# A change to a kernel

A Trainium2 kernel in Tile. Each change is traced through the code before it is run; then its result is given, and at the end why.

## The inputs

From the reference program:

~~~python
D_MODEL = 1024
BATCH = 1
SEQ = 256
DEPTH = 1
POOL_WINDOWS = (2, 4, 8, 16)
N_POOL_GROUPS = len(POOL_WINDOWS)
POOL_GROUP_DIM = D_MODEL // 8
POOL_WIDTH = N_POOL_GROUPS * POOL_GROUP_DIM
SSD_WIDTH = D_MODEL
SSD_HEAD_DIM = 64
SSD_HEADS = SSD_WIDTH // SSD_HEAD_DIM
SSD_GROUPS = 2
HEADS_PER_GROUP = SSD_HEADS // SSD_GROUPS
SSD_STATE = 128
SSD_CONV = 4
SSD_CHUNK = 128
CONV_DIM = SSD_WIDTH + 2 * SSD_GROUPS * SSD_STATE
MIX_WIDTH = POOL_WIDTH + SSD_WIDTH
IN_PROJ_DIM = POOL_WIDTH + SSD_WIDTH + CONV_DIM + SSD_HEADS
PEER_HEADS = 8
PEER_TOPK = 16
N_KEYS = 128
N_EXPERTS = N_KEYS * N_KEYS
D_KEY = 256
PEER_BLOCK = 128
N_MOD = 6
EPS = 1e-6
CHUNK = 64
LRU_WIDTH = D_MODEL
LRU_HEADS = 8
LRU_HEAD_DIM = LRU_WIDTH // LRU_HEADS
LRU_CONV = 4
LRU_C = 8.0
CONV_WIDTH = D_MODEL
CONV_GROUPS = 8
CONV_K = 3
N_BRANCHES = 2
IN_COLS = 2 * LRU_WIDTH + 3 * CONV_WIDTH + N_BRANCHES * D_MODEL
PEER_NKEYS = 128
PEER_N = PEER_NKEYS * PEER_NKEYS
PEER_DKEY = 256
def setup_inputs(seed=0):
    out = dict(first_inputs(seed))
    for name, value in second_inputs(seed + 1).items():
        if name != "x":
            out[name + "_2"] = value
    return out
def setup_inputs(seed=0):
    import zlib
    import numpy as np
    out = dict(_drawn_inputs(seed))
    spreads = {}
    factors = {'norm_mix': 2.856,
     'norm_ffn': 3.074,
     'pool_b': 3.633,
     'conv_b': 3.037,
     'ssd_norm': 3.465,
     'conv_a_b_2': 2.71,
     'b_a_2': 41.267,
     'b_x_2': 28.609,
     'final_g_2': 23.828,
     'd_skip': 19.202}
    for name, (base, spread) in spreads.items():
        noise = np.random.default_rng([zlib.crc32(name.encode()), seed]).standard_normal(out[name].shape)
        drawn = base * np.exp(spread * noise) if base else spread * noise
        out[name] = __import__('jax').numpy.asarray(drawn.astype(out[name].dtype))
    for name, factor in factors.items():
        out[name] = (out[name] * factor).astype(out[name].dtype)
    return out
~~~

## The kernel

This version passes the check below. Parts that the changes do not touch are left out, as marked.

~~~python
import numpy as _np
import concourse.bass as bass
import concourse.bacc as _bacc
import concourse.tile as _tile
from concourse import mybir as _mybir
from concourse.bass_utils import run_bass_kernel_spmd as _run
F32 = _mybir.dt.float32
F32R = _mybir.dt.float32r
F16 = _mybir.dt.float16
I32 = _mybir.dt.int32
U32 = _mybir.dt.uint32
AF = _mybir.ActivationFunctionType
ALU = _mybir.AluOpType
AX = _mybir.AxisListType
PSUM = bass.MemoryType.PSUM
T = 256
D = 1024
KT = 8
NK = 128
# ... lines 20 to 30 stand in the diff
UP = 32768.0
RAW = 3
PREP = 2
NEG = -3.0e38
_VECS = [("c", 8), ("b_ada", 48), ("norm_mix", 8), ("norm_ffn", 8), ("pool_b", 4), ("pool_scale", 4),
         ("conv_w", 48), ("conv_b", 12), ("ssd_norm", 8), ("d_skip", 8), ("norm_final", 8),
         ("norm1", 8), ("conv_a_w", 32), ("conv_a_b", 8), ("b_a", 8), ("b_x", 8), ("lam", 8),
         ("conv_b_w", 24), ("norm2", 8), ("final", 8)]
_VOFF = {}
_n = 0
for _k, _w in _VECS:
    _VOFF[_k] = (_n, _w)
    _n += _w
NV = _n
class Net:
    def __init__(self, tc, a, out):
        self.tc, self.nc, self.a, self.out = tc, tc.nc, a, out
        self.items = []
        self.fetched = self.prepped = self.taken = 0
    def v(self, name, j=0, n=1):
        o, w = _VOFF[name]
        return self.vecs[:, o + j:o + j + n]
    def sbuf(self, name, bufs=1, side="left"):
        return self.tc.tile_pool(name=name, bufs=bufs, side=side, reuse_waits="tile")
    def psum(self, name, bufs):
        return self.tc.tile_pool(name=name, bufs=bufs, space=PSUM, reuse_waits="tile")
    def plan(self, key, index, eng=None, spare=False):
        self.items.append([key, index, eng, None, spare])
    def fetch_to(self, n):
        while self.fetched < min(n, len(self.items)):
            it = self.items[self.fetched]
            it[3] = self.stream.tile([128, KT, 128], F32, name="raw", bufs=RAW)
            self.nc.sync.dma_start(it[3], self.a[it[0]][it[1]])
            self.fetched += 1
    def high(self, n):
        it = self.items[n]
        if isinstance(it[3], tuple):
            return
        self.fetch_to(n + 1)
        if it[4]:
            hi, lo = self.extra
        else:
            hi = self.stream.tile([128, KT, 128], F32R, name="whi", bufs=3)
            lo = self.stream.tile([128, KT, 128], F32R, name="wlo", bufs=3)
        self.nc.scalar.copy(hi, it[3])
        it[3] = it[3], hi, lo
    def low(self, n):
        it = self.items[n]
        if len(it[3]) == 3:
            raw, hi, lo = it[3]
            (self.nc.gpsimd if it[2] == "pool" else self.nc.vector).tensor_sub(lo, raw, hi.bitcast(F32))
            it[3] = hi, lo
    def prep_to(self, n):
        while self.prepped < min(n, len(self.items)):
            self.high(self.prepped)
            self.low(self.prepped)
            self.prepped += 1
            self.fetch_to(self.prepped + RAW)
    def take(self, key, index, prep=PREP):
        n = self.taken
        it = self.items[n]
        assert it[:2] == [key, index], (it[:2], key, index)
        self.prep_to(n + prep + 1)
        self.taken += 1
        return it[3]
    def split(self, hi, lo, src):
        self.nc.scalar.copy(hi, src)
        self.nc.vector.tensor_sub(lo, src, hi.bitcast(F32))
    def product_steps(self, ps, key, index, xh, xl, clear=True, prep=PREP):
        nc = self.nc
        hi, lo = self.take(key, index, prep)
        for k in range(KT):
            nc.tensor.matmul(ps, hi[:, k], xh[:, k], start=k == 0 and clear, stop=False, skip_group_check=True)
            nc.tensor.matmul(ps, hi[:, k], xl[:, k], start=False, stop=False, skip_group_check=True)
            nc.tensor.matmul(ps, lo[:, k], xh[:, k], start=False, stop=k == KT - 1, skip_group_check=True)
            yield
    def product(self, ps, *args, **kw):
        for _ in self.product_steps(ps, *args, **kw):
            pass
        return ps
    def proj(self, key, index, xh, xl):
        return self.product(self.pp.tile([128, T], F32, name="mm"), key, index, xh, xl)
    def pair(self, ps, steps, xh, xl, prep=PREP):
        gens = [self.product_steps(ps[n], *steps[n], xh, xl, prep=prep - n) for n in range(2)]
        for k in range(KT):
            for g in gens:
                next(g)
            yield
        for g in gens:
            next(g, None)
    def rsqrt(self, y, v, t):
# ... lines 122 to 125 left out
        for _ in range(3):
# ... lines 127 to 149 left out
        ps = self.pm.tile([128, T], F32, name="sm")
        self.nc.tensor.matmul(ps, self.ones, dg.rearrange("p c t -> p (c t)"), start=True, stop=True)
        return ps
    def row(self, ps):
        self.nc.scalar.copy(self.rrow, ps)
        return self.rrow
    def square(self, x):
        sq = self.sqs.pop(0)
        self.sqs.append(sq)
# ... lines 159 to 161 left out
        self.acc_sq = (self.pm.tile([128, 2, w.shape[2]], F32, name="sm"), w)
        return self.acc_sq[0]
    def add_sum(self, sq, k):
        ps, w = self.acc_sq
# ... lines 166 to 174 left out
    def total_sum(self):
        ps = self.pm.tile([128, 2, 1], F32, name="sm")
# ... lines 177 to 179 left out
        self.sqs.append(self.total)
        return ps
    def norm_steps(self, x, r, g, shift, wk):
        nc = self.nc
        ts = {}
        for k in range(KT + 1):
            if k < KT:
                t = wk.tile([128, T], F32, name="nt", bufs=3)
                nc.vector.scalar_tensor_tensor(t, x[:, k], g[:, k:k + 1], r, op0=ALU.mult, op1=ALU.mult)
                if shift is None:
                    nc.scalar.copy(self.hh[:, k], t)
                else:
                    nc.scalar.activation(self.hh[:, k], t, AF.Identity, bias=shift[:, k:k + 1])
                ts[k] = t
            if k > 0:
                t, k = ts.pop(k - 1), k - 1
                if shift is not None:
                    nc.vector.scalar_tensor_tensor(self.hl[:, k], t, shift[:, k:k + 1], self.hh[:, k].bitcast(F32),
                                                   op0=ALU.add, op1=ALU.subtract)
                else:
                    nc.vector.tensor_sub(self.hl[:, k], t, self.hh[:, k].bitcast(F32))
            yield
    def lead_in(self, ps, steps, sums, n, at, then):
        both = self.pair(ps[:2], steps[:2], self.gh, self.gl)
        sums = sums()
        for _ in range(at):
# ... lines 206 to 209 left out
        for _ in both:
            pass
        for j in (2, 3):
            for k, _ in enumerate(self.product_steps(ps[j], *steps[j], self.gh, self.gl)):
# ... lines 214 to 225 left out
    def lead_split(self, k, g):
# ... lines 227 to 231 left out
        if k < KT:
            nc.scalar.mul(self.gh[:, k, :T], self.x[:, k], g[:, k:k + 1])
# ... lines 234 to 237 left out
    def silu_c(self, th):
        nc = self.nc
        nc.scalar.activation(th, self.crow, AF.Tanh, scale=0.5)
        nc.scalar.mul(self.crow, self.crow, 0.5)
# ... lines 242 to 245 left out
    def ada(self, j, pool=False):
        w = self.aw.pop(j)
# ... lines 248 to 255 left out
    def log1p_exp(self, out, e, shape, pool):
# ... lines 257 to 265 left out
        yield
        for d in (15, 13, 11, 9, 7, 5, 3):
            nc.vector.scalar_tensor_tensor(p, p, 1.0 / d, z2, op0=ALU.add, op1=ALU.mult)
            if d % 6 == 3:
                yield
        nc.vector.scalar_tensor_tensor(p, p, 1.0, z, op0=ALU.add, op1=ALU.mult)
        nc.vector.tensor_scalar(out, p, 2.0, None, op0=ALU.mult)
    def softplus(self, out, x, shape, pool):
        nc = self.nc
        m = pool.tile(shape, F32, name="sm", bufs=1)
# ... lines 276 to 278 left out
        yield
        yield from self.log1p_exp(m, e, shape, pool)
        nc.vector.scalar_tensor_tensor(out, x, 0.0, m, op0=ALU.max, op1=ALU.add)
    def conv(self, out, src, n, w, name, f, bias=None):
# ... lines 283 to 286 left out
        nc.scalar.activation(out, src, AF.Identity, scale=col(n - 1), bias=0.0 if bias is None else bias)
# ... lines 288 to 291 left out
    def plan_mixer1(self):
        for n, i in enumerate(self.M1):
# ... lines 294 to 298 left out
    def mixer1(self, constants):
        tc, nc, a = self.tc, self.nc, self.a
        with self.sbuf("m1") as m1, self.sbuf("w1", 2) as wk, self.psum("q1", 3) as self.pp, self.psum("p1", 3) as px:
# ... lines 302 to 307 left out
            with self.sbuf("early") as self.ap:
# ... lines 309 to 311 left out
                def load(n):
                    for _ in range(n):
                        if todo:
                            self.ada_load(todo.pop(0))
# ... lines 316 to 324 left out
                for b in range(2):
# ... lines 326 to 329 left out
                    nc.scalar.copy(self.crow[:, 512 * b:512 * b + 512], pc.rearrange("p a b -> p (a b)"))
# ... lines 331 to 336 left out
                def scaled(k):
# ... lines 338 to 342 left out
                    if k < 6:
                        nc.scalar.activation(self.hh[:, k], xs[:, k], AF.Identity, scale=g[:, k:k + 1],
                                             bias=m[:, k:k + 1])
                        nc.scalar.activation(h[k], xs[:, k], AF.Identity, scale=g[:, k:k + 1], bias=m[:, k:k + 1])
                    else:
                        nc.vector.tensor_scalar(h[k], xs[:, k], g[:, k:k + 1], m[:, k:k + 1], op0=ALU.mult,
                                                op1=ALU.add)
                        nc.scalar.copy(self.hh[:, k], h[k])
                def rest(k):
                    nc.vector.tensor_sub(self.hl[:, k], h.pop(k), self.hh[:, k].bitcast(F32))
# ... lines 353 to 356 left out
                first = [self.pp.tile([128, T], F32, name="mm") for _ in range(2)]
                both = self.pair(first, [("w_in", i) for i in self.M1[:2]], self.hh, self.hl, prep=1)
                for f in range(KT):
                    self.add_sum(self.square(self.x[:, f]), f)
                for k in range(KT):
# ... lines 362 to 379 left out
                    for f in rests.get(k, ()):
                        rest(f)
                    if k == 6:
                        for _ in range(5):
                            next(both)
                self.prep_to(3)
                for _ in both:
# ... lines 387 to 419 left out
            def time_steps(pd):
                dtr = m1.tile([16, T], F32, name="dtr")
                nc.scalar.copy(dtr, pd[:16])
                yield
                pt = px.tile([128, 2, 16], F32, name="aux")
                for c in range(2):
                    nc.tensor.transpose(pt[:, c], dtr[:, c * 128:c * 128 + 128], self.ident[:16, :16])
                dtx = m1.tile([128, 2, 16], F32, name="dtx")
                nc.vector.tensor_add(dtx, pt, v16[:, None, :16].to_broadcast([128, 2, 16]))
                yield from self.softplus(dtT, dtx, [128, 2, 16], m1)
                da = m1.tile([128, 2, 16], F32, name="da")
                nc.vector.tensor_mul(da, dtT, aneg[:, None, :].to_broadcast([128, 2, 16]))
                yield
                yield
# ... lines 434 to 439 left out
                nc.scalar.copy(asT, pb[:, :2])
                nc.scalar.copy(ah, pa.rearrange("p c t -> p (c t)"))
                yield
# ... lines 443 to 445 left out
                yield
            def b_rows():
# ... lines 448 to 450 left out
                nc.scalar.copy(Bt, pb)
            def scores():
                pc = px.tile([128, 2, 2, 128], F32, name="aux")
                for gi in range(2):
                    for c in range(2):
                        s = slice(c * 128, c * 128 + 128)
                        nc.tensor.matmul(pc[:, gi, c], bc[:, gi, s], bc[:, 2 + gi, s], start=True, stop=True)
                post.append(lambda: nc.vector.tensor_mul(
                    cbt.rearrange("p g c t -> p (g c) t"), pc.rearrange("p g c t -> p (g c) t"),
                    U[:, None, :].to_broadcast([128, 4, 128])))
            def steps_in(q):
                for c in range(2):
                    pt = px.tile([128, 4, 128], F32, name="aux")
                    for j in range(4):
                        nc.tensor.transpose(pt[:, j], xs[:, 4 * q + j, c * 128:c * 128 + 128], self.ident)
                    def scaled(c=c, pt=pt):
                        nc.vector.tensor_mul(xdt[:, c, 8 * q:8 * q + 8],
                                             pt.rearrange("p a (b e) -> p (a b) e", e=64),
                                             dtT[:, c, 8 * q:8 * q + 8, None].to_broadcast([128, 8, 64]))
                    post.append(scaled)
            xes = []
            def states_in(gi):
# ... lines 473 to 475 left out
                xes.append(xe)
            def states(gi):
                ph = px.tile([128, 512], F32, name="aux")
                nc.tensor.matmul(ph, Bt[:, gi], xes.pop().rearrange("p a b -> p (a b)"), start=True, stop=True)
                nc.scalar.copy(hT[:, gi], ph)
            mts, ces = {}, {}
            def decays(p):
# ... lines 483 to 489 left out
                for j in range(2):
                    for c in range(2):
                        nc.scalar.activation(mt[:, j, c], pr[:, j, c * 128:c * 128 + 128], AF.Relu, scale=-1.0,
                                             bias=asT[:, c, 2 * p + j:2 * p + j + 1])
# ... lines 494 to 500 left out
                post.append(scaled)
            def outputs(p):
                gi = p // 4
                py = px.tile([128, T], F32, name="aux")
                mt, ce = mts.pop(p), ces.pop(p)
                for b in range(2):
                    h = 2 * p + b
                    q = slice(64 * b, 64 * b + 64)
# ... lines 509 to 514 left out
                def gated():
                    y = wk.tile([128, T], F32, name="yo", bufs=4)
                    nc.vector.scalar_tensor_tensor(y, xs[:, p], self.v("d_skip", p), py, op0=ALU.mult, op1=ALU.add)
                    nc.vector.scalar_tensor_tensor(y, y, 0.5, zs.pop(p), op0=ALU.mult, op1=ALU.mult)
                    def parts():
                        self.add_square(y, p)
                        gn = self.v("ssd_norm", p)
                        nc.scalar.mul(yh[:, 4 + p], y, gn)
                        post.append(lambda: nc.vector.scalar_tensor_tensor(
                            yl[:, 4 + p], y, gn, yh[:, 4 + p].bitcast(F32), op0=ALU.mult, op1=ALU.subtract))
                    post.append(parts)
                post.append(gated)
            wins = (2, 4, 8, 16)
            pooled = []
            def pool_in(i, ps):
# ... lines 530 to 532 left out
                nc.scalar.copy(u[:, 16:], ps)
# ... lines 534 to 542 left out
                pooled.append((i, mx))
            def pool_out():
                gi, mx = pooled.pop(0)
# ... lines 546 to 550 left out
                def parts():
                    nc.scalar.copy(yh[:, gi], t)
                    post.append(lambda: nc.vector.tensor_sub(yl[:, gi], t, yh[:, gi].bitcast(F32)))
                post.append(parts)
            def evac(i, ps):
                if i >= 12:
                    acc = wk.tile([128, T], F32, name="cva", bufs=3)
                    self.conv(acc, ps, 4, hcw, "conv_w", i - 12, bias=hcw[:, 48 + i - 12:49 + i - 12])
                    dst = xs[:, i - 12] if i < 20 else bc[:, i - 20]
                    def silu():
                        th = wk.tile([128, T], F32, name="th")
                        nc.scalar.activation(th, acc, AF.Tanh)
                        post.append(lambda: nc.vector.scalar_tensor_tensor(dst, th, 1.0, acc, op0=ALU.add,
                                                                           op1=ALU.mult))
                    post.append(silu)
                elif i < 4:
                    pool_in(i, ps)
                else:
# ... lines 569 to 571 left out
                    post.append(lambda: nc.vector.scalar_tensor_tensor(zs[i - 4], th, 1.0, ps, op0=ALU.add,
                                                                       op1=ALU.mult))
            late = list(range(16, 28)) + list(range(32, 36)) + [j for k in range(28, 32) for j in (k, 8 + k)]
            lates = list(late)
            def load(n):
                for _ in range(n):
                    if late:
                        self.ada_load(late.pop(0))
# ... lines 580 to 588 left out
            times = time_steps(first[0])
            next(times)
            evac(self.M1[1], first[1])
            for n, i in list(enumerate(self.M1))[2:]:
                ps = self.proj("w_in", i, self.hh, self.hl)
                if n == 3:
                    load(2)
                if n < 13:
# ... lines 597 to 600 left out
                    self.high(self.prepped)
                    next(times, None)
                else:
                    catch_up()
                    self.high(self.prepped)
# ... lines 606 to 615 left out
                if n >= 5:
                    self.ada(lates.pop(0), n in (22, 24))
# ... lines 618 to 620 left out
            def out(f):
                q = ps[f] = self.pp.tile([128, 2, T], F32, name="mm")
                self.product(q[:, 0], "w_outs", f, yh[:, 4:], yl[:, 4:])
# ... lines 624 to 632 left out
            def residual(f):
# ... lines 634 to 639 left out
                def parts():
                    self.add_square(self.x[:, f], f)
                    nc.scalar.mul(self.gh[:, f, :T], self.x[:, f], self.g1[:, f:f + 1])
                    post.append(lambda: nc.vector.scalar_tensor_tensor(
                        self.gl[:, f, :T], self.x[:, f], self.g1[:, f:f + 1], self.gh[:, f, :T].bitcast(F32),
                        op0=ALU.mult, op1=ALU.subtract))
                post.append(parts)
            nf1 = m1.tile([128, KT], F32, name="nf1")
            def modulation(k, n):
                ks = slice(k, k + n)
# ... lines 650 to 653 left out
                nc.scalar.copy(self.gh[:, ks, T:], sh)
                nc.vector.tensor_sub(self.gl[:, ks, T:], sh, self.gh[:, ks, T:].bitcast(F32))
            def ada():
                self.ada(lates.pop(0))
# ... lines 658 to 661 left out
            for _ in range(KT - 2):
# ... lines 663 to 667 left out
            for _ in two:
# ... lines 669 to 694 left out
    def plan_mixer2(self):
        for n, i in enumerate(self.M2):
# ... lines 697 to 699 left out
    def mixer2(self, sums, g):
        tc, nc, a = self.tc, self.nc, self.a
        with self.sbuf("m2") as m2, self.sbuf("w2", 2) as wk, self.psum("q2", 4) as self.pp, \
# ... lines 703 to 712 left out
            def p(i):
                return self.proj("w_in2", i, self.hh, self.hl)
            lead = [px.tile([128, T], F32, name="aux") for _ in range(2)]
            lead += [self.pp.tile([128, T], F32, name="mm") for _ in range(2)]
            r, row = self.lead_in(lead, [("w_in2", 8 + f) for f in range(4)], sums, 1, 4, (2, 4))
            norm = self.norm_steps(self.x, row, g, None, wk)
            for _ in range(3):
                next(norm)
            two = [self.pp.tile([128, T], F32, name="mm") for _ in range(2)]
            for k, _ in enumerate(self.pair(two, [("w_in2", 12), ("w_in2", 13)], self.hh, self.hl, prep=1)):
# ... lines 723 to 739 left out
            def gates(f):
# ... lines 741 to 744 left out
                nc.scalar.activation(tr, pr[:, 0], AF.Tanh, scale=0.5, bias=hb[:, f:f + 1])
                nc.scalar.activation(ti, pr[:, 1], AF.Tanh, scale=0.5, bias=hb[:, 8 + f:9 + f])
                nc.scalar.activation(al[:, f], tr, AF.Exp, scale=nsp[:, f:f + 1], bias=nsp[:, f:f + 1])
                nc.scalar.activation(th[:, f], tr, AF.Tanh, scale=sp[:, f:f + 1], bias=sp[:, f:f + 1])
# ... lines 749 to 751 left out
            for f in range(8):
                self.conv(xc[:, f], p(f), 4, self.v("conv_a_w", 0, 32), "conv_a_w", f, bias=self.v("conv_a_b", f))
# ... lines 754 to 760 left out
            for f in range(8):
                vb, cv = w(), w()
                nc.scalar.copy(vb, p(16 + f))
                if f == 0:
                    gates(7)
                    self.high(self.prepped)
# ... lines 767 to 782 left out
            for f in range(8):
# ... lines 784 to 786 left out
                if f < 7:
                    self.high(self.prepped)
# ... lines 789 to 792 left out
    def top16(self, srcs, vals, idxs, pool, n):
# ... lines 794 to 801 left out
        def first():
            eight(srcs, slice(0, 8))
            for c in two:
                reps.append(pool.tile([128, n], F32, name=f"rep{n}", bufs=2))
                nc.vector.match_replace(out=reps[c], in_to_replace=vals[c][:, 0:8], in_values=srcs[c], imm_value=NEG)
        yield first
        yield lambda: eight(reps, slice(8, 16))
    def decode(self, rt, I, P, K, h):
# ... lines 810 to 813 left out
            nc.vector.tensor_copy(kf.rearrange("p a n -> p n a"), I[:, 2 * h:2 * h + 2].rearrange("p s c a -> p (s c) a"))
            pi = rt.tile([128, 2, 2, 16], I32, name="pi", bufs=2)
            nc.vector.tensor_scalar(pi[:, 0], P[:, :, h].bitcast(I32), 4, None, op0=ALU.arith_shift_right)
            nc.vector.tensor_scalar(pi[:, 1], P[:, :, h].bitcast(I32), 15, None, op0=ALU.bitwise_and)
            pf = rt.tile([128, 16, 4], F16, name="pf", bufs=2)
            nc.vector.tensor_copy(pf.rearrange("p j n -> p n j"), pi.rearrange("p s c j -> p (s c) j"))
            nc.vector.tensor_tensor(oh, pf[:, :, None, :].to_broadcast([128, 16, 16, 4]),
                                    self.iota4[:, None].to_broadcast([128, 16, 16, 4]), op=ALU.is_equal)
        yield positions
        yield lambda: nc.vector.tensor_mul(oh, oh, kf[:, None, :, :].to_broadcast([128, 16, 16, 4]))
        yield lambda: nc.vector.tensor_reduce(K.rearrange("p s c h j -> p (s c) h j")[:, :, h],
                                              oh.rearrange("p j a n -> p n j a"), op=ALU.add, axis=AX.X)
    def softmax(self, rt, G, B):
        nc = self.nc
        def powers():
            nc.vector.tensor_tensor(G, B, B[:, :, 0:1].to_broadcast([128, 16, 16]), op=ALU.subtract)
            nc.scalar.activation(G, G, AF.Exp)
        def shares():
            s = rt.tile([128, 16, 1], F32, name="gs")
            nc.vector.tensor_reduce(s, G, op=ALU.add, axis=AX.X)
            nc.vector.reciprocal(s, s)
            nc.vector.tensor_mul(G, G, s.to_broadcast([128, 16, 16]))
        return powers, shares
    def peer_steps(self):
        out = [("lead", 0), ("lead", 1), ("lead", 2), ("lead", 3), ("q", 4), ("S", 0)]
        done = 1
        for j in range(5, 16):
            for _ in range(2):
                out.append(("S", done))
                done += 1
            out.append(("q", j))
        while done < N0:
            out.append(("S", done))
            done += 1
        out.append(("keys", 0))
        while done < N1:
            out.append(("E", done))
            done += 1
        for r in range(RING + HELD):
            out.append(("R" if r < RING else "H", done, r))
            done += 1
        out.append(("gate", 0))
        for n in range(NK):
            if done < NK:
                out.append(("S", done))
                done += 1
            out.append(("U", n))
        return out
    def plan_peer(self, wq, down, up):
        early, late = 2, False
        for st in self.peer_steps():
            if st[0] in ("q", "lead"):
                self.plan(wq, st[1], eng=None,
                          spare=st == ("lead", 1))
            elif st[0] in "SERH":
                self.plan(down, st[1], eng=None)
                if late:
                    early = max(early - 1, 0)
            elif st[0] == "gate":
                late = True
            elif st[0] == "U":
                self.plan(up, st[1], eng=None)
                early = max(early - 1, 0)
    def peer(self, wq, keys, down, up, gelu, g, shift, before, finish):
        tc, nc, a = self.tc, self.nc, self.a
        steps = self.peer_steps()
        with self.sbuf("pk") as pk, self.psum("ps", 2) as self.pp, self.psum("pacc", 1) as pacc, \
                tc.tile_pool(name="xd", bufs=1, space=bass.MemoryType.DRAM) as xd:
            kI = pk.tile([128, T // 2, 2, 2], F16, name="kI")
            kI2 = pk.tile([128, T], F32, name="kI2")
            kG = pk.tile([128, T // 2, 2, 2], F16, name="kG")
            acc = [pacc.tile([128, 2, 256], F32, name=f"acc{i}") for i in (2, 3, 0, 1)]
            acc = acc[2:] + acc[:2]
            def S(i):
                return self.proj(down, i, self.hh, self.hl)
            with self.sbuf("rt") as rt:
                kt = rt.tile([128, 16, 128], F32, name="keys")
                V = rt.tile([128, 16, 2, 16], F32, name="V")
                I = rt.tile([128, 16, 2, 16], U32, name="I")
                B = rt.tile([128, 2, 8, 16], F32, name="B")
                P = rt.tile([128, 2, 8, 16], U32, name="P")
                K = rt.tile([128, 2, 2, 8, 16], F32, name="K")
                q = {}
                def query(j, ps):
                    q[j] = rt.tile([128, T], F32, name="qT", bufs=6)
                    nc.scalar.copy(q[j], ps)
                def score(j):
                    ps = self.pm.tile([128, 2, 128], F32, name="sm")
                    for c in range(2):
                        nc.tensor.matmul(ps[:, c], q[j][:, c * 128:c * 128 + 128], kt[:, j], start=True, stop=True)
                    sc = rt.tile([128, 2, 128], F32, name="sc", bufs=3)
                    nc.scalar.copy(sc, ps)
                    two = range(2)
                    work.extend((.9, fn) for fn in self.top16(
                        [sc[:, c] for c in two], [V[:, j, c] for c in two], [I[:, j, c] for c in two], rt, 128))
                    if j % 2:
                        h = j // 2
                        cand = [rt.tile([128, 16, 16], F32, name="cand", bufs=2) for _ in two]
                        def pairs():
                            for c in two:
                                nc.vector.tensor_add(cand[c], V[:, j - 1, c, :, None].to_broadcast([128, 16, 16]),
                                                     V[:, j, c, None, :].to_broadcast([128, 16, 16]))
                        work.append((.7, pairs))
                        work.extend((1.7, fn) for fn in self.top16(
                            [cand[c].rearrange("p a b -> p (a b)") for c in two], [B[:, c, h] for c in two],
                            [P[:, c, h] for c in two], rt, 256))
                        work.extend((1.3, fn) for fn in self.decode(rt, I, P, K, h))
                        if j == 15:
                            powers, shares = self.softmax(rt, G.rearrange("p c h a -> p (c h) a"),
                                                          B.rearrange("p c h a -> p (c h) a"))
                            work.insert(len(work) - 2, (.4, powers))
                            work.insert(len(work) - 1, (.5, shares))
                W = self.gh.shape[2]
                lead = [acc[j].rearrange("p b t -> p (b t)")[:, :W] for j in range(4)]
                def sums():
                    for _ in range(5):
                        yield
                    self.summed = self.total_sum()
                _, row = self.lead_in(lead, [(wq, j) for j in range(4)], sums, 0, 6, (3, 1))
                nc.sync.dma_start(kt, a[keys])
                norm = self.norm_steps(self.x, row, g, shift, rt)
                next(norm)
                next(norm)
                two = [self.pp.tile([128, T], F32, name="mm") for _ in range(2)]
                for _ in self.pair(two, [(wq, 4), (down, 0)], self.hh, self.hl):
                    next(norm, None)
                query(4, two[0])
                self.prep_to(self.taken + 2)
                for j in range(4):
                    q[j] = rt.tile([128, T], F32, name="qT", bufs=6)
                    nc.vector.tensor_mul(q[j], lead[j][:, :T], row)
                self.close_lead()
                x1 = self.sbuf("x1", side="right")
                X1 = x1.__enter__().tile([128, N1, T], F32, name="X1")
                nc.scalar.activation(X1[:, 0], two[1], gelu)
                if shift is not None:
                    qs = rt.tile([128, 4], F32, name="qs")
                    for j in range(4):
                        nc.scalar.copy(qs[:, j:j + 1], lead[j][:, T:T + 1])
                        nc.scalar.activation(q[j], q[j], AF.Identity, bias=qs[:, j:j + 1])
                xk = xd.tile([128, KT, T], F32, name="xk")
                nc.gpsimd.dma_start(xk, self.x)
                work = []
                scored = 0
                n = 6
                G = rt.tile([128, 2, 8, 16], F32, name="G")
                def keys_in():
                    yield
                    for c in range(2):
                        cs, qs = slice(c * 128, c * 128 + 128), slice(c * 64, c * 64 + 64)
                        pt = self.pm.tile([128, 3, 128], F32, name="sm")
                        pairs = pt.rearrange("p i (q t) -> p i q t", t=2)
                        for i, src in enumerate((K[:, 0, c], K[:, 1, c], G[:, c])):
                            nc.tensor.transpose(pt[:, i], src.rearrange("p a b -> p (a b)"), self.ident)
                        nc.scalar.copy(kI[:, qs].rearrange("p q k t -> p k q t"), pairs[:, :2])
                        nc.scalar.mul(kG[:, qs, 0], pairs[:, 2], UP)
                        nc.scalar.copy(kI2[:, cs], pt[:, 1])
                        nc.vector.scalar_tensor_tensor(kG[:, qs, 1], pairs[:, 2], UP, kG[:, qs, 0], op0=ALU.mult,
                                                       op1=ALU.subtract)
                keysin = None
                while steps[n][0] != "keys" or work:
                    kind, j = steps[n][:2]
                    ready = len(q)
                    if kind == "q":
                        query(j, self.proj(wq, j, self.hh, self.hl))
                        n += 1
                    elif kind == "S":
                        nc.scalar.activation(X1[:, j], S(j), gelu)
                        n += 1
                    left = DRIP if kind == "S" else DRIP - 1.2
                    while left > 0:
                        if sum(c for c, _ in work) < DRIP and scored < min(ready, 16):
                            score(scored)
                            scored += 1
                        if not work:
                            break
                        c, fn = work.pop(0)
                        fn()
                        left -= c
                    if not work and scored == 16:
                        keysin = keysin or keys_in()
                        next(keysin, None)
                for _ in keysin:
                    pass
            n += 1
            with self.sbuf("dn") as dn:
                X2 = dn.tile([128, NK - N1, T], F32, name="X2")
                acts = {}
                def gated(i):
                    wf = X2[:, i - N1]
                    nc.vector.tensor_mul(wf, wf, acts.pop(i))
                held = {}
                with self.sbuf("og") as og:
                    hot = {}
                    ng = T // 4
                    seconds = {}
                    def one_hot2():
                        for m in range(SHARE - 1, ng, SHARE):
                            o2 = og.tile([128, 4, 128], F16, name="oh2", bufs=2)
                            seconds[m] = [o2[:, j] for j in range(4)]
                            for j in range(4):
                                nc.scalar.activation(o2[:, j], self.iota, AF.Abs, scale=-1.0,
                                                     bias=kI2[:, 4 * m + j:4 * m + j + 1])
                                if j % 2:
                                    yield
                            nc.scalar.activation(o2, o2, AF.Relu, scale=-1.0, bias=1.0)
                            for _ in range(SHARE - 2):
                                yield
                    some = one_hot2()
                    def one_hots(m):
                        next(some, None)
                        if m >= ng:
                            return
                        ts = slice(2 * m, 2 * m + 2)
                        oh = og.tile([128, 2, 2, 128, 2], F16, name="oh", bufs=3)
                        k = 1 if m in seconds else 2
                        nc.vector.tensor_tensor(oh[:, :, :k], self.iota2[:, None, None].to_broadcast([128, 2, k, 128, 2]),
                                                kI[:, ts, :k, None].to_broadcast([128, 2, k, 128, 2]),
                                                op=ALU.is_equal)
                        yield
                        og1 = og.tile([128, 2, 2, 128, 2], F16, name="og1", bufs=2)
                        nc.vector.tensor_mul(og1, oh[:, :, :1].to_broadcast([128, 2, 2, 128, 2]),
                                             kG[:, ts, :, None].to_broadcast([128, 2, 2, 128, 2]))
# ... lines 1037 to 1061 stand in the diff
                            else:
                                held[i] = ps
                    side = ahead()
                    total = (N1 - N0 + RING + HELD) * KT
# ... lines 1066 to 1071 stand in the diff
                            next(side, None)
                            pulled += 1
                    for m in range(2):
                        for _ in one_hots(m):
                            pass
                        beside(0)
                    for m in range(ng + LAG):
                        if m < ng:
                            ahead_hots = one_hots(m + 2)
                            next(ahead_hots, None)
                            pool, tag = (self.pm, "sm") if m % 2 else (self.pp, "mm")
                            pg = pool.tile([128, 4, 128], F32, name=tag)
                            o2, o1 = hot.pop(m)
                            for j in range(4):
                                for b in range(2):
                                    nc.tensor.matmul(pg[:, j], o2[j], o1[:, j // 2, b, :, j % 2], start=b == 0, stop=b == 1,
                                                     skip_group_check=True)
                            pend.append(pg)
                        beside(m)
                        if m < LAG:
                            next(ahead_hots, None)
                        else:
                            pv = pend.pop(0).rearrange("p t e -> p e t")
                            ts = slice(t0, t0 + 4)
# ... lines 1096 to 1109 stand in the diff
                with self.sbuf("ga") as ga:
                    def act(i, ps):
                        g = ga.tile([128, T], F32, name="ge", bufs=2)
                        nc.scalar.activation(g, ps, gelu)
                        acts[i] = g
                        gated(i)
                    def weights(i):
                        if i >= NK:
                            return None
                        wf = X1[:, i] if i < N1 else X2[:, i - N1]
                        wh = ga.tile([128, T], F32R, name="wh", bufs=2)
                        wl = ga.tile([128, T], F32R, name="wl", bufs=2)
                        self.split(wh, wl, wf)
                        return wh, wl
                    def bank(d):
                        return acc[d % 4][:, d // 4]
                    def spread_up(i, d, hi, lo, wh, wl):
                        o = bank(d)
                        nc.tensor.matmul(o, hi[:, d], wh, start=i == 0 and d < 4, stop=False, skip_group_check=True)
                        nc.tensor.matmul(o, hi[:, d], wl, start=False, stop=False, skip_group_check=True)
                        nc.tensor.matmul(o, lo[:, d], wh, start=False, stop=i == NK - 1, skip_group_check=True)
                    waiting = list(acts)
                    for i in held:
                        act(i, held[i])
                    w = weights(0)
                    for kind, i in steps[n:]:
                        if waiting:
                            gated(waiting.pop(0))
                            if not waiting:
                                nc.gpsimd.dma_start(self.x, xk)
                        if kind == "S":
                            act(i, S(i))
                            continue
                        if i == N1 + 1:
                            x1.__exit__(None, None, None)
                            more = before()
                        if i > N1 + 1:
                            next(more, None)
                        wc, w = w, weights(i + 1)
                        if i < NK - 2:
                            hi, lo = self.take(up, i)
                            for d in range(8):
                                spread_up(i, d, hi, lo, *wc)
                        elif i == NK - 2:
                            before_last = (*self.take(up, i), *wc)
                            self.prep_to(self.taken + 3)
                        else:
                            hi, lo = self.take(up, i, prep=0)
                            for d in range(10):
                                if d < 8:
                                    spread_up(i - 1, d, *before_last)
                                if d > 1:
                                    spread_up(i, d - 2, hi, lo, *wc)
                                    finish(d - 2, bank(d - 2))
    def build(self):
        tc, nc, a = self.tc, self.nc, self.a
        self.plan_mixer1()
        self.plan_peer("w_query", "down", "up")
        self.plan_mixer2()
        self.plan_peer("w_query2", "down2", "up2")
        with tc.manual_schedule(), tc.tile_pool(name="const", bufs=1) as const, \
                tc.tile_pool(name="stream", bufs=2) as self.stream, \
                tc.tile_pool(name="np", bufs=1) as self.np, \
                tc.tile_pool(name="pm", bufs=2, space=PSUM) as self.pm:
            self.x = const.tile([128, KT, T], F32, name="x")
            self.vecs = const.tile([128, NV], F32, name="vecs")
# ... lines 1176 to 1184 left out
            self.hh = const.tile([128, KT, T], F32R, name="hh")
            self.hl = const.tile([128, KT, T], F32R, name="hl")
# ... lines 1187 to 1198 left out
            def before1():
                self.ap, self.abufs = self.open_lead(n=10), 1
                lam, e = self.v("lam", 0, 8), self.v("c", 0, 8)
                for _ in self.log1p_exp(e, e, [128, 8], self.ap):
                    yield
# ... lines 1204 to 1210 left out
                yield
                yield
                self.silu_c(self.ap.tile([128, D], F32, name="aw", bufs=1))
                for j in range(40, 48):
                    self.ada_load(j)
                    yield
                    yield
                    self.ada(j)
                self.ada_done(40, 48)
            def before2():
                self.lead_pool = self.sbuf("lead", side="right")
                self.scratch_in(self.lead_pool.__enter__(), 9)
                yield
            def first(d, ps):
# ... lines 1225 to 1227 left out
                sq.append(self.square(self.x[:, d]))
# ... lines 1229 to 1231 left out
            def second(d, ps):
# ... lines 1233 to 1238 left out
                else:
                    last.append(self.square(x))
                if d < 2:
                    nc.scalar.mul(x, x, self.v("final", d))
            def both_sums():
                self.summed = self.sums(og2)
                for d in range(KT):
                    if d and d % 2 == 0:
                        yield
                    self.add_sum(sq[d], d)
                while True:
                    yield
            self.mixer1(constants)
            self.peer("w_query", "keys", "down", "up", AF.Gelu, self.g1, self.mod[:, 24:32],
                      before1, first)
# ... lines 1254 to 1256 left out
            ps = self.pm.tile([128, 2], F32, name="sm")
            parts = [*last[:2], self.total, last[2]]
            for n, sq in enumerate(parts):
# ... lines 1260 to 1281 left out
def _layout(i):
# ... lines 1283 to 1287 left out
    def tiles(w, kc=None):
# ... lines 1289 to 1298 left out
    z["vecs"] = _np.ascontiguousarray(_np.concatenate([cols(src[k]) for k, _ in _VECS], axis=1))
# ... lines 1300 to 1314 left out
    for s, d, u in (("", "expert_down", "expert_up"), ("2", "peer_u_2", "peer_v_2")):
        w = i[d][0].reshape(NK, NK, KT, 128)
        z["down" + s] = _np.ascontiguousarray(w.transpose(0, 3, 2, 1))
# ... lines 1318 to 1337 left out
~~~

## The check

Each version is built for the chip and then run in the instruction-level simulator with its race detector on. The run must end, and the outputs must be finite and agree with the reference within bounds. A version can fail by a data race, a semaphore race, a deadlock, NaN or inf, wrong values, a read of memory that it has not written, or a refusal by the build. The simulator fills memory that was never written with NaN and refuses most reads of bytes that still belong to an earlier tile. Tile gives a tile its slot at its first write; tiles of one tag take their slots in the order in which the code first writes them, while other ready work may be reordered; a deadlock over slots is found when the kernel is built. The race detector takes semaphore waits and drains, with what follows from them, as order. Queue order serves between TensorE's matmuls and transposes, except in the row-tile case below; on another engine it does not order a compute instruction's write after an earlier compute instruction's read, whatever the distance. It also counts as data races, when nothing orders them, two engines on one PSUM bank and 32-partition quadrant, reads included; two matmuls from different row tiles of one tiling mode into one bank and quadrant; and two Pool instructions in which different Q7 cores both read or both write the same 16 partitions, the cores being counted from each operand's start partition. A wait on an engine's compute instruction covers its earlier compute instructions. Most reads of SBUF or PSUM bytes last written under another tensor's name are refused, padding included.

## Change 1, to the kernel above

~~~diff
--- before.py
+++ after.py
@@ -20,11 +20,11 @@
 H = 8
 EPS = 1e-6
 N0 = 34
-N1 = 48
+N1 = 64
 RING = 8
 HELD = 8
 LAG = 2
-SHARE = 4
+SHARE = 8
 LEAD = 12
 TRAIL = 8
 DRIP = 2.0
@@ -1037,25 +1037,30 @@
                         hot[m] = seconds.pop(m, None) or [oh[:, j // 2, 1, :, j % 2] for j in range(4)], og1
                     there = N0
                     t0 = 0
+                    def product(ps, i, **kw):
+                        for k, _ in enumerate(self.product_steps(ps, down, i, self.hh, self.hl, prep=1, **kw)):
+                            if k == 2:
+                                self.high(self.prepped)
+                            yield
                     def ahead():
                         nonlocal there
                         for kind, i, *r in steps[n:n + N1 - N0 + RING + HELD]:
                             if kind == "E":
                                 ps = acc[(i - N0) % 4][:, 0]
-                                yield from self.product_steps(ps, down, i, self.hh, self.hl)
+                                yield from product(ps, i)
                                 t1 = t0 + 8 if t0 else 0
                                 nc.scalar.activation(X1[:, i, t1:], ps[:, t1:], gelu)
                                 if not t0:
                                     there += 1
                                     continue
-                                t = og.tile([128, 128], F32, name="act", bufs=1)[:, :t1]
+                                t = og.tile([128, T], F32, name="act", bufs=1)[:, :t1]
                                 nc.scalar.activation(t, ps[:, :t1], gelu)
                                 first.append((t1, X1[:, i, :t1], t))
                                 continue
                             r = r[0]
                             slot = (r + N1 - N0) % 4 if kind == "R" else r - RING
                             ps = acc[slot % 4][:, slot // 4]
-                            yield from self.product_steps(ps, down, i, self.hh, self.hl, clear=slot < 4)
+                            yield from product(ps, i, clear=slot < 4)
                             if kind == "R":
                                 acts[i] = self.x[:, r]
                                 nc.scalar.activation(acts[i], ps, gelu)
@@ -1066,6 +1071,17 @@
                     pulled = 0
                     pend = []
                     first = []
+                    late = []
+                    copies = []
+                    def rest():
+                        for pv, ts, k in copies:
+                            if k < N1:
+                                nc.scalar.mul(X1[:, k:, ts], pv[:, k:N1], 1.0 / UP)
+                            nc.scalar.mul(X2[:, :, ts], pv[:, N1:], 1.0 / UP)
+                        copies.clear()
+                        for o, t in late:
+                            nc.vector.tensor_mul(o, o, t)
+                        late.clear()
                     def beside(m):
                         nonlocal pulled
                         while pulled < min(total, LEAD + (total - LEAD - TRAIL) * m / ng):
@@ -1096,14 +1112,13 @@
                             nc.vector.scalar_tensor_tensor(X1[:, :there, ts], pv[:, :there], 1.0 / UP,
                                                            X1[:, :there, ts], op0=ALU.mult, op1=ALU.mult)
                             next(ahead_hots, None)
-                            if there < N1:
-                                nc.scalar.mul(X1[:, there:, ts], pv[:, there:N1], 1.0 / UP)
-                            nc.scalar.mul(X2[:, :, ts], pv[:, N1:], 1.0 / UP)
+                            rest()
+                            copies.append((pv, ts, there))
                             t0 += 4
                             while first and first[0][0] == t0:
-                                _, o, t = first.pop(0)
-                                nc.vector.tensor_mul(o, o, t)
                                 there += 1
+                                late.append(first.pop(0)[1:])
+                    rest()
                     for _ in side:
                         pass
                 n += N1 - N0 + RING + HELD + 1
~~~

### Trace

1. The diff, hunk by hunk.
- Constants: `N1` 48 to 64, `SHARE` 4 to 8. `X1` becomes [128, 64, 256], `X2` [128, 64, 256], "E" steps 14 to 30, `total` (30+8+8)·8 = 368.
- New `product` wraps `product_steps` with `prep=1` and calls `self.high(self.prepped)` at k == 2. It touches the tags `raw`, `whi`, `wlo` (3 slots each).
- In `ahead`: both products use the wrapper, and tag `act` widens to [128, 256], still `bufs=1`.
- New `late`, `copies`, `rest()`.
- Main loop: the ScalarE copies out of `pv` (tags `sm`, `mm`) and the VectorE `tensor_mul(o, o, t)` move into the next `rest()`. A final `rest()` follows the loop.

2. SBUF space. `X1` grows by 16 KiB per partition and `X2` shrinks by 16 KiB, so the sum during `dn` stays 128 KiB, plus 512 B for `act`. While `rt` is open, `X1` adds 16 KiB, but `X2` (64 KiB or more) is not yet allocated then. The pools of `before()` open after `x1.__exit__`, when `X2` is smaller than before. The full total needs lines left out.

3. Weight slots. `take(n, prep=1)` prepares through item n+1, so `prepped` = n+2. At k == 2, `high(n+2)` writes a third `whi` tile while n and n+1 are live: 3 of 3. The slot is that of n-1, whose matmuls are all traced. `lo` of n+2 is written by `low` in the next `prep_to`, where `high` returns early on the tuple. Item n+2 was already fetched by `fetch_to(self.prepped + RAW)`. At the first "E" step the earlier `prep=2` has left `prepped` = n+2, and the same count holds. Later takes with `prep=2` hold n, n+1, n+2 as well.

4. `SHARE` = 8. `one_hot2` yields 2 + 6 = 8 times per group. `one_hots(x)` makes the call number x+1 to `some`. For m = 7, calls 1 and 2 write the four Abs columns, call 3 the Relu, and `one_hots(7)` consumes it at call 8. Call 9 starts m = 15. The last group, m = 63, starts at call 57 and has its Relu at call 59, before call 64. Two `oh2` slots suffice.

5. Pacing of `side`. The target is 12 + 348·m/64 = 12 + 5.4375·m. `t0` at `beside(m)` is 0 for m ≤ 2 and 4(m-2) after. The tail of step e (i = 34+e) runs at pull 8(e+1)+1, the first m whose target exceeds 8(e+1).
- e=0: pull 9, in the first `beside(0)`; e=1: m=1. Both have `t0` = 0, so `there` = 36.
- e=2: m=3, `t1` = 12. e=3: m=4, `t1` = 16. e=4: m=6, `t1` = 24. e=5: m=7, `t1` = 28. e=6: m=9, `t1` = 36.
- e=29: target above 240 at m=42 (240.4), `t1` = 168, inside the widened 256 columns and beyond the old 128.
At m = 65 the target is 365.4, and `for _ in side` drains the rest.

6. Values in `X1`. An entry made at `beside(m)` pops at the end of trip m+1, where `t0` becomes 4m = `t1`. Each tail falls in a different trip, so the `t1` are distinct and the equality test is met. `copies.append((pv, ts, there))` stores `there` before the increment, so row i gets its gate columns up to `t1` by copy. The copy of trip m+1 runs in `rest()` of trip m+2, before the `late` multiply in the same call. Do deferred copies overwrite the activation `X1[:, i, t1:]`? A tail at `beside(m)` writes from column 4m, and the pending copy covers 4(m-3) to 4(m-2): disjoint. The arithmetic is unchanged.

7. PSUM tiles `pg`. pg(k) is read by VectorE in trip k+2 and now by ScalarE in trip k+3, after the VectorE read of pg(k+1). Tags alternate with two slots each, so pg(k+4) reuses the slot of pg(k) in trip k+4, after that `rest()`. The last, pg(63), is copied by the final `rest()`. The two engines on one tile are ordered by the dependency tracking of Tile. No "S" product uses `mm` inside this loop.

8. The single slot of `act`. Question: is each `t` read before the next `t` is written, in ScalarE's and VectorE's traced order? Lines: write `nc.scalar.activation(t, ps[:, :t1], gelu)`, read `nc.vector.tensor_mul(o, o, t)`.
- t(e=2) is written in `beside(3)` with `t1` = 12.
- Trip 3 ends with `t0` = 8, no pop.
- `beside(4)`: target 33.75, pull 33 runs the tail of e=3 and writes t(e=3) under tag `act`, `bufs=1`.
- Trip 4 ends with `t0` = 12, and t(e=2) goes into `late`.
- `rest()` of trip 5 traces the copy of columns 8 to 12 on ScalarE, then the multiply reading t(e=2).
So t(e=3) needs the slot before the reader of t(e=2) is traced. In the passing version the target was 12 + 3.4375·m, so tails were at least two trips apart and the multiply came at the end of trip m+1. Now tails are one or two trips apart and the reader comes in trip m+2 after `beside(m+2)`, so every pair overlaps.

9. Following it. The activation writing t(e=3) waits for the release of t(e=2), which needs the multiply. The multiply reads `X1[:, 36, :12]`, whose columns 4 to 8 and 8 to 12 come from `nc.scalar.mul(X1[:, k:, ts], ...)` in `rest()` of trips 4 and 5, both traced on ScalarE after the waiting activation. The Trainium skill, PSUM — Partial Sum Buffer, states that the ScalarE and VectorE queues are strict FIFO. The build runs under `tc.manual_schedule()`, taken here as keeping traced order; then activation, multiply and copies form a cycle. The printed lines do not define that mode further.

10. If reordering were allowed, could the copies pass the blocked activation? They need only pg(1) and pg(2), which do not depend on t(e=3), so the cycle could open. The same test for later pairs also depends only on earlier `pg`. The finding therefore rests on the fixed order, which the hand interleaving with generators throughout the kernel depends on.

11. Remaining places. "R" slots: (r + 30) % 4 continues the rotation of (i - 34) % 4, since 30 "E" steps end on bank index 1. "H" slots 0 to 3 clear their bank and 4 to 7 use `clear=False` on the other half, which overwrites where bits are clear. `i == N1 + 1` = 65 closes `x1` after `weights(63)` was taken at i = 62, and leaves 62 trips for `more`.

12. Weighing. Indices, values, weight slots and PSUM reuse close in steps 3 to 7 and 11. Space is uncertain but bounded by step 2. A pass would need the scheduler to move the copies ahead of the blocked activation.

Verdict before the run: it deadlocks (chance of passing: 14 in 100).

### Result

The version deadlocked.

~~~text
DeadlockException: Deadlock detected!
Tile act_4621 (needed by I-4622, InstActivation from kernel.py::1057) is waiting for a slot of tag 'act' (without tag= or offset=, a tile's tag is its name) of pool 'og' (bufs=1); all of that tag's slots are held by act_4572.
Tile sm_4639 (needed by I-4640, InstMatmult from kernel.py::1103) is waiting for a slot of tag 'sm' (without tag= or offset=, a tile's tag is its name) of pool 'pm' (bufs=2); all of that tag's slots are held by sm_4492, sm_4559.
Tile og1_4670 (needed by I-4671, InstTensorTensor from kernel.py::1035) is waiting for a slot of tag 'og1' (without tag= or offset=, a tile's tag is its name) of pool 'og' (bufs=2); all of that tag's slots are held by og1_4596, og1_4633.
Tile raw_4693 (needed by I-4694, InstDMACopy from kernel.py::63) is waiting for a slot of tag 'raw' (without tag= or offset=, a tile's tag is its name) of pool 'stream' (bufs=3); all of that tag's slots are held by raw_4515, raw_4575, raw_4624.
If the tiles on a line above must be live at the same time, raise bufs= for their tag or give some of them another tag.
  line 1348, in kernel: with _tile.TileContext(nc) as tc:
~~~

## Trying a fix

Step 8 found this fault: `act_4621`, the tile of e=3 from `beside(4)`, waits for the only `act` slot, held by `act_4572` of e=2. `sm_4639`, pg(5), follows, because the copy of pg(1) is traced behind `I-4622`. The `og1` and `raw` lines likely follow too.

~~~diff
--- before.py
+++ after.py
@@ -1054,5 +1054,5 @@
                                     there += 1
                                     continue
-                                t = og.tile([128, T], F32, name="act", bufs=1)[:, :t1]
+                                t = og.tile([128, 168], F32, name="act", bufs=2)[:, :t1]
                                 nc.scalar.activation(t, ps[:, :t1], gelu)
                                 first.append((t1, X1[:, i, :t1], t))
@@ -1104,4 +1104,5 @@
                                                      skip_group_check=True)
                             pend.append(pg)
+                        rest()
                         beside(m)
                         if m < LAG:
@@ -1113,5 +1114,4 @@
                                                            X1[:, :there, ts], op0=ALU.mult, op1=ALU.mult)
                             next(ahead_hots, None)
-                            rest()
                             copies.append((pv, ts, there))
                             t0 += 4
~~~

With `rest()` ahead of `beside(m)`, a tile written in trip m is read in trip m+2 before any new tail. Two neighbouring trips hold at most two tails, so two slots suffice, even for the tails at m = 12, 13 and 14. The largest `t1` is 168, so both slots take 1344 B per partition instead of 1024 B. The copy of pg(m-4) still precedes pg(m). The remaining risk is the unseen SBUF total, or a fault that the deadlock hid. Chance of passing: 80 in 100.

The patched version was refused by the build.

~~~text
ValueError: Not enough space for pool "og" with 13.3125 kb per partition, max_allocated=0 in MemoryType.SB. There was 13 kb per partition left
  Pool allocated at kernel.py:1006
  line 1349, in kernel: Net(tc, aps, out).build()
  line 1185, in build: with tc.manual_schedule(), tc.tile_pool(name="const", bufs=1) as const, \
~~~

### A second try, on top of the first

The first patch fell short. The build stopped while allocating pools, so its order of reads was never tested. The message gives `og` 13.3125 kb against 13 kb left. `oh2` takes 2 kb, `oh` 6 and `og1` 4, which makes 12. Two slots of 168 floats add 1.3125 kb, and even one more slot of `T` floats would not fit. One repair is to hold the overlapping activations without new SBUF. `self.x` is already free here: `nc.gpsimd.dma_start(xk, self.x)` saved it, and "R" steps later put their activations into its rows. Row `i % RING` gives each "E" temporary its own place for eight steps. It beats narrowing `act`, since neighbouring tails need up to 164 and 168 columns together, more than 1 kb. The earlier `rest()` may stay.

~~~diff
--- before.py
+++ after.py
@@ -1054,5 +1054,5 @@
                                     there += 1
                                     continue
-                                t = og.tile([128, 168], F32, name="act", bufs=2)[:, :t1]
+                                t = self.x[:, i % RING, :t1]
                                 nc.scalar.activation(t, ps[:, :t1], gelu)
                                 first.append((t1, X1[:, i, :t1], t))
~~~

`og` falls to 12 kb, and no `act` slot remains to wait for. A row is reused eight "E" steps later, over eleven trips on, while its reader comes two trips on. The last temporary, item 63 in row 7, is read in trip 44, long before the "R" step of that row. The save to `xk` and the reload of `self.x` stay ordered around all uses. The remaining risk is a pool opened later or a fault not yet reached. Chance of passing: 85 in 100.

The patched version passed the check.

The run confirms that the version builds and passes the check with the temporaries in rows of `self.x`; it was not run on a chip. The patch cures the fault. The moved `rest()`, which no run tested alone, gives up part of the deferral: the copies and multiplies now come before `beside(m)`. Where the forecast has a row reused "over eleven trips on", it is eleven or twelve. No other printed place needs mending.

## Why change 1 failed

The rule is that a tile of a tag with `bufs=1` can be written only after the last reader of the previous one, so that reader may not depend on work queued behind the new write. The fixed ScalarE order under `tc.manual_schedule()` supplies the second half: the copies are traced behind the new write and did not pass it. Before the change, 3.4375 pulls per trip kept tails at least two trips apart, and the multiply came at the end of trip m+1.

On a chip. The build stops while the instructions are being ordered, so no program exists and nothing reaches a chip.

The trace in hindsight. Step 8 decided it, and step 9 closed the cycle through the deferred ScalarE copies. Recounted, the pacing of step 5 holds (tails at m = 3, 4, 6, 7, 9, 42). The reading of `tc.manual_schedule()` as keeping traced order, in steps 9 and 10, was a guess; the deadlock on `act` settles that the copies did not pass the blocked activation. Step 2 rested on left-out lines. The first try's refusal shows how close the space was: 13 kb were left for `og`, exactly what the failing version's `og` takes. The patched version passes with the weight slots of step 3, the `one_hot2` pacing of step 4 and the slots of step 11 unchanged. Steps 6 and 7 are borne out with `rest()` moved ahead of `beside(m)`.

To carry over. When a change defers the last reader of a tile or speeds up a generator that writes tiles of the same tag, run the pacing by hand and count how many tiles of that tag are live against `bufs`. If the next write comes first, check whether the reader is itself queued behind that write on its engine, or depends, directly or through other engines, on work that is. Before raising `bufs`, add up the pool, and look for a buffer that is already idle.
